# A change to a kernel

A Trainium2 kernel in raw Bass. Each change is traced through the code before it is run; then its result is given, and at the end why.

## The inputs

From the reference program:

~~~python
D_MODEL = 1024
BATCH = 1
SEQ = 512
DEPTH = 1
CHUNK = 64
N_FOX_HEADS = 8
N_SB_HEADS = 8
HEAD_DIM = D_MODEL // (N_FOX_HEADS + N_SB_HEADS)
FOX_WIDTH = N_FOX_HEADS * HEAD_DIM
SB_WIDTH = N_SB_HEADS * HEAD_DIM
MIX_WIDTH = FOX_WIDTH + SB_WIDTH
PROJ_DIM = 3 * FOX_WIDTH + N_FOX_HEADS + 3 * SB_WIDTH
Q_BLOCK = 128
N_EXPERTS = 32
TOP_K = 4
D_FF = D_MODEL
SWIGLU_LIMIT = 7.0
SWIGLU_ALPHA = 1.702
MOE_BLOCK = 128
RMS_EPS = 1e-5
kernel_name = "hymba_fox_stickbreaking_moe_block"
_drawn_inputs = setup_inputs
def setup_inputs(seed: int = 0) -> dict:
    key = jax.random.key(seed)
    ks = jax.random.split(key, 16)
    nrm = jax.random.normal
    L = DEPTH
    x = nrm(ks[0], (BATCH, SEQ, D_MODEL), jnp.float32)
    norm1_g = 1.0 + 0.02 * nrm(ks[1], (L, D_MODEL), jnp.float32)
    w_in = nrm(ks[2], (L, D_MODEL, PROJ_DIM), jnp.float32) * D_MODEL ** -0.5
    b_f = jnp.linspace(1.0, 5.0, N_FOX_HEADS, dtype=jnp.float32)[None, :] + 0.1 * nrm(ks[3], (L, N_FOX_HEADS), jnp.float32)
    g_fox = 1.0 + 0.02 * nrm(ks[4], (L, FOX_WIDTH), jnp.float32)
    g_sb = 1.0 + 0.02 * nrm(ks[5], (L, SB_WIDTH), jnp.float32)
    w_out = nrm(ks[6], (L, MIX_WIDTH, D_MODEL), jnp.float32) * MIX_WIDTH ** -0.5
    norm2_g = 1.0 + 0.02 * nrm(ks[7], (L, D_MODEL), jnp.float32)
    w_router = nrm(ks[8], (L, D_MODEL, N_EXPERTS), jnp.float32) * D_MODEL ** -0.5
    b_router = 0.01 * nrm(ks[9], (L, N_EXPERTS), jnp.float32)
    w1 = nrm(ks[10], (L, N_EXPERTS, D_MODEL, 2 * D_FF), jnp.float32) * D_MODEL ** -0.5
    b1 = 0.01 * nrm(ks[11], (L, N_EXPERTS, 2 * D_FF), jnp.float32)
    w2 = nrm(ks[12], (L, N_EXPERTS, D_FF, D_MODEL), jnp.float32) * D_FF ** -0.5
    b2 = 0.01 * nrm(ks[13], (L, N_EXPERTS, D_MODEL), jnp.float32)
    norm_f_g = 1.0 + 0.02 * nrm(ks[14], (D_MODEL,), jnp.float32)
    return {"x": x, "norm1_g": norm1_g, "w_in": w_in, "b_f": b_f, "g_fox": g_fox,
            "g_sb": g_sb, "w_out": w_out, "norm2_g": norm2_g, "w_router": w_router,
            "b_router": b_router, "w1": w1, "b1": b1, "w2": w2, "b2": b2,
            "norm_f_g": norm_f_g}
def setup_inputs(seed=0):
    import zlib
    import numpy as np
    out = dict(_drawn_inputs(seed))
    spreads = {}
    factors = {'b1': 8.0, 'b2': 8.0, 'norm_f_g': 2.876}
    for name, (base, spread) in spreads.items():
        noise = np.random.default_rng([zlib.crc32(name.encode()), seed]).standard_normal(out[name].shape)
        drawn = base * np.exp(spread * noise) if base else spread * noise
        out[name] = __import__('jax').numpy.asarray(drawn.astype(out[name].dtype))
    for name, factor in factors.items():
        out[name] = (out[name] * factor).astype(out[name].dtype)
    return out
~~~

## The kernel

This version passes the check below. Parts that the changes do not touch are left out, as marked.

~~~python
import concourse.bass as bass
from concourse import mybir
from contextlib import ExitStack
F32 = mybir.dt.float32
F32R = mybir.dt.float32r
BF16 = mybir.dt.bfloat16
I32 = mybir.dt.int32
U32 = mybir.dt.uint32
ACT = mybir.ActivationFunctionType
ALU = mybir.AluOpType
AX = mybir.AxisListType
P = 128
D = 1024
KT = D // P
S = 512
TT = S // P
NH = 8
HD = 64
# ... lines 19 to 23 left out
ALPHA = 1.702
MASKED = -1e30
BANK = 512
SLOT = 2048
SLOTS = 12
PIECE = 1024
STAGES = 4
PAIRS = 4
STICK = PAIRS * TT
STEPS = 2 * STICK
OVER = S * TOPK // P - 1
ITEMS = E + OVER
TILES = 24
W_IN_LOADS, W_OUT_LOADS = 12, 4
W_IN_PIECES, W_OUT_PIECES = TILES, KT
MOE0 = W_IN_PIECES + W_OUT_PIECES
OPROJ_PIECES = W_OUT_PIECES
W1P, W2P = 2 * KT, KT
# ... lines 42 to 72 stand in the diff
    w_in_d, w_out_d, w_router_d = w_in[0], w_out[0], w_router[0]
    w1_d = w1[0].rearrange("e (k p) n -> e k p n", p=P)
    w2_d = w2[0].rearrange("e (k p) n -> e k p n", p=P)
    with ExitStack() as ctx:
        def sb(name, shape, dt=F32):
            return ctx.enter_context(nc.sbuf_tensor(name, shape, dt))
        def sem(name):
            return ctx.enter_context(nc.semaphore(name))
        tn_d = nc.dram_tensor("tn_scratch", (S, D), F32, kind="Internal").ap()
        x2_d = nc.dram_tensor("x2_scratch", (S, D), F32, kind="Internal").ap()
        y_d = nc.dram_tensor("y_scratch", (S * TOPK, D), F32, kind="Internal").ap()
        ring = sb("ring", [P, SLOTS * SLOT])
        ring_at = nc.sbuf_base - 4 * SLOTS * SLOT
        stage_hi = sb("stage_hi", [P, STAGES, PIECE], F32R)
        stage_lo = sb("stage_lo", [P, STAGES, PIECE], F32R)
        act_hi = sb("act_hi", [P, KT * S], F32R)
        act_lo = sb("act_lo", [P, KT * S], F32R)
        qk = sb("qk", [P, 16, S])
# ... lines 91 to 93 left out
        identF = sb("identF", [P, P])
# ... lines 95 to 100 left out
        before = sb("before", [P, P], BF16)
# ... lines 102 to 116 left out
        def in_slot(name, shape, dt, z, first=0):
            return over(name, shape, dt, ring_at + 4 * (z * SLOT + first))
        hT_hi = act_hi[:].rearrange("p (k t) -> p k t", k=KT)
        hT_lo = act_lo[:].rearrange("p (k t) -> p k t", k=KT)
        wo_hi = act_hi[:].rearrange("p (k n) -> p k n", k=4)
        wo_lo = act_lo[:].rearrange("p (k n) -> p k n", k=4)
        xT_hi = act_hi[:, 0:D].rearrange("p (k s) -> p k s", k=KT)
        xT_lo = act_lo[:, 0:D].rearrange("p (k s) -> p k s", k=KT)
        aT_hi = act_hi[:, D:2 * D].rearrange("p (k s) -> p k s", k=KT)
        aT_lo = act_lo[:, D:2 * D].rearrange("p (k s) -> p k s", k=KT)
        def slot(z):
            return ring[:, z * SLOT:(z + 1) * SLOT]
        sp_hi = in_slot("sp_hi", [P, 2, 1280], F32R, 0)
        sp_lo = in_slot("sp_lo", [P, 2, 1280], F32R, 0, 2560)
        lbuf = in_slot("lbuf", [P, 2, 2, BANK], F32, 0, 5120)
        sel_raw = in_slot("sel_raw", [P, NH, P], F32, 0)
        pt_hi = in_slot("pt_hi", [P, 2, 13, P], F32R, 0)
        pt_lo = in_slot("pt_lo", [P, 2, 13, P], F32R, 0, 26 * P)
        f_sum = in_slot("f_sum", [P, S], F32, 3, 1024)
        f_neg = in_slot("f_neg", [P, S], F32, 3, 1536)
        av_hi = in_slot("av_hi", [P, 2, 2, BANK], F32R, 4)
        av_lo = in_slot("av_lo", [P, 2, 2, BANK], F32R, 5)
        wf_hi = in_slot("wf_hi", [P, KT, P], F32R, 4)
        g1b = in_slot("g1b", [P, D], F32, 4, 1024)
        wf_lo = in_slot("wf_lo", [P, KT, P], F32R, 5)
        sqjunk = in_slot("sqjunk", [P, D], F32, 5, 1024)
        fox_hi = in_slot("fox_hi", [P, 4, S], F32R, 4)
        fox_lo = in_slot("fox_lo", [P, 4, S], F32R, 5)
        stick_hi = in_slot("stick_hi", [P, 4, S], F32R, 6)
        stick_lo = in_slot("stick_lo", [P, 4, S], F32R, 7)
        xs_all = in_slot("xs_all", [P, TT, D], F32, 6)
        xs = [xs_all[:, t, :] for t in range(TT)]
        q_hi = over("q_hi", [P, 2, S], F32R, qk_at)
        q_lo = over("q_lo", [P, 2, S], F32R, qk_at + 4096)
        k_hi = over("k_hi", [P, 2, S], F32R, qk_at + 8192)
        k_lo = over("k_lo", [P, 2, S], F32R, qk_at + 12288)
        v_hi = over("v_hi", [P, 2, TT, P], F32R, qk_at + 16384)
        v_lo = over("v_lo", [P, 2, TT, P], F32R, qk_at + 20480)
        vT = over("vT", [P, S], F32, qk_at + 24576)
        c_all = over("c_all", [P, S], F32R, qk_at + 26624)
        sel8 = over("sel8", [P, NH, P], F32R, qk_at + 28672)
        pbuf = over("pbuf", [P, 2, 2, BANK], F32, room_at)
        tri_raw = over("tri_raw", [P, P], F32, room_at)
        one_raw = over("one_raw", [P, P], F32, room_at + 512)
        f_max = over("f_max", [P, S], F32, room_at + 8192)
        bias1 = over("bias1", [P, D], F32R, room_at)
# ... lines 163 to 168 left out
        x2 = [ring[:, 10 * SLOT + t * D:10 * SLOT + (t + 1) * D] for t in range(TT)]
# ... lines 170 to 175 left out
        b1raw = slot(9)[:, 0:D]
        b2raw = slot(9)[:, D:D + BANK]
        g2b = slot(8)[:, 0:D]
        small = slot(8)[:, D:2 * D]
# ... lines 180 to 187 left out
        bank = [zpair[i // 2][:, i % 2, :] for i in range(4)]
# ... lines 189 to 191 left out
        ss1, rs1, r1 = cols[:, 0:4], cols[:, 4:8], cols[:, 8:12]
# ... lines 193 to 200 left out
        epsc = cols[:, 92:93]
# ... lines 202 to 215 left out
        h_sq, h_rs, h_norm, h_turned, h_hi, h_lo = (sem(n) for n in ("h_sq", "h_rs", "h_norm", "h_turned", "h_hi", "h_lo"))
        proj_hi, proj_lo, vt_copied, v_turned = (sem(n) for n in ("proj_hi", "proj_lo", "vt_copied", "v_turned"))
# ... lines 218 to 221 left out
        loga_ready, a_ready, av_hi_r, av_lo_r, pvs_done = (sem(n) for n in ("loga_ready", "a_ready", "av_hi_ready", "av_lo_ready", "pvs_done"))
# ... lines 223 to 252 left out
        def piece_load(g):
            return load_of(g) if g < TILES else W_IN_LOADS + (g - TILES) // 2
        def piece_ap(g):
            raw = slot(w_slot(piece_load(g)))
            if g < TILES:
# ... lines 258 to 260 left out
        def piece_stage(stage, wo, g):
            if g < TILES:
                return stage[:, g % STAGES, :].rearrange("p (k n) -> p k n", k=KT)
            return stage[:, g % STAGES, :] if g < TILES + 4 else wo[:, g - TILES - 4, :]
# ... lines 265 to 283 left out
        def _(sp):
            for t in range(TT):
                sp.dma_start(xs[t], x_d[t * P:(t + 1) * P, :]).then_inc(x_in[t], 16)
# ... lines 287 to 312 left out
            for g in range(4):
                sp.dma_start(b1raw[32 * g:32 * g + 32, :], b1[0][:, g // 2 * D:(g // 2 + 1) * D]).then_inc(bias_in, 16)
# ... lines 315 to 323 left out
            def load_body(e_w1, e_w2, c, waits):
                z = (c + 8) % SLOTS
                if waits is not None:
# ... lines 327 to 364 left out
            def load_residual(signals):
                for t in range(TT):
                    sp.dma_start(ring[:, t * 5 * D:t * 5 * D + D], x2_d[t * P:(t + 1) * P, :]).then_inc(signals[t], 16)
# ... lines 368 to 401 left out
            for t in range(TT):
                o = t * 5 * D
                for j in range(TOPK):
                    sp.dma_start(ring[:, o + (j + 1) * D:o + (j + 2) * D],
                                 y_d.rearrange("(t j) d -> t j d", j=TOPK)[t * P:(t + 1) * P, j, :]).then_inc(fin_in[t][j + 1], 16)
            for t in range(TT):
                sp.wait_ge(fin_ready, t + 1)
                sp.dma_start(out_d[t * P:(t + 1) * P, :], ring[:, t * 5 * D:t * 5 * D + D]).then_inc(out_done, 16)
# ... lines 410 to 412 left out
        def _(pool):
# ... lines 414 to 417 left out
            def fill(ap, value):
                link(pool, "pool", nc.gpsimd.memset(ap, value))
            def choose(ap, pattern, op, fill_value, base, mult):
                return nc.gpsimd.affine_select(out=ap, in_=ap, pattern=pattern, compare_op=op, fill=fill_value,
# ... lines 422 to 430 left out
            fill(identF[:], 0.0)
            constant(choose(identF[:], [[-1, P]], ALU.not_equal, 1.0, 0, 1))
            constant(nc.gpsimd.memset(epsc, EPS))
            fill(bfc, 0.0)
            for g in range(4):
                pool.dma_start(bfc[32 * g:32 * g + NH, :], b_f.rearrange("a h -> h a"), allow_slow_non_contiguous=True).then_inc(vec_in, 16)
            fill(identB[:], 0.0)
            constant(choose(identB[:], [[-1, P]], ALU.not_equal, 1.0, 0, 1))
            fill(maskF, 0.0)
            constant(choose(maskF, [[-1, P]], ALU.is_ge, MASKED, 0, 1))
            fill(maskS, 0.0)
            constant(choose(maskS, [[1, P]], ALU.is_gt, MASKED, 0, -1))
            fill(before[:], 1.0)
            constant(choose(before[:], [[1, P]], ALU.is_gt, 0.0, 0, -1))
            constant(nc.gpsimd.memset(ones[:], 1.0))
            constant(nc.gpsimd.memset(onesB[:], 1.0))
            constant(count_up(iotas[:], [[1, P]], 0, 0))
            for g in range(4):
                constant(count_up(cols[32 * g:32 * g + 32, 62:63], [[0, 1]], 0, 1))
            constant(count_up(row1, [[TOPK * P, TT], [1, TOPK]], 1, TOPK))
            fill(tri_raw[:], -1.0)
            constant(choose(tri_raw[:], [[-1, P]], ALU.is_ge, 0.0, 0, 1))
            constant(nc.gpsimd.memset(one_raw[:], -1.0))
            fill(sel_raw[:], 0.0)
            for g in range(4):
                constant(choose(sel_raw[32 * g:32 * g + NH], [[-1, NH], [0, P]], ALU.not_equal, 1.0, 0, 1))
            constant(nc.gpsimd.memset(wf_hi[:].bitcast(F32), 0.0))
            constant(nc.gpsimd.memset(wf_lo[:].bitcast(F32), 0.0))
            bound, zero = pool.alloc_register("bound"), pool.alloc_register("nought")
            pool.reg_mov(zero, 0)
            def gather(i):
                if not (isinstance(i, int) and i == 0):
                    pool.wait_ge(x_turned, i)
                nc.gpsimd.tensor_copy(gidx[:], gtab[:, i:i + 1] if isinstance(i, int) else gtab[:, bass.ds(i, 1)]
                                      ).then_inc(idx_copied, 1)
                pool.wait_ge(idx_copied, i + 1)
                pool.reg_add(bound, zero, S - 1)
                nc.gpsimd.indirect_dma_start(out=gath, out_offset=None, in_=tn_d[:, :],
                                             in_offset=bass.IndirectOffsetOnAxis(ap=gidx[:, 0:1], axis=0),
                                             bounds_check=bound, oob_is_err=False).then_inc(gathered, 16)
            def scatter(i):
                pool.wait_ge(y_ready, i + 1)
                nc.gpsimd.tensor_copy(sidx[:], stab[:, i:i + 1] if isinstance(i, int) else stab[:, bass.ds(i, 1)]
                                      ).then_inc(sidx_copied, 1)
                pool.wait_ge(sidx_copied, i + 1)
                pool.reg_add(bound, zero, S * TOPK - 1)
# ... lines 477 to 494 left out
            with pool.If(n_over > 0):
                gather(E)
                gather(E + 1)
                with pool.Fori(E + 1, ITEMS - 1) as i:
                    gather(i + 1)
                    scatter(i - 1)
                for i in range(ITEMS - 2, ITEMS):
                    scatter(i)
            nc.gpsimd.memset(gidx[:], 0).then_inc(all_scattered, 1)
        @block.scalar
        def _(act):
            def hi(dst, src, wait_full, wait_used):
                if wait_full is not None:
                    act.wait_ge(*wait_full)
                if wait_used is not None:
                    act.wait_ge(used, wait_used)
                nc.scalar.copy(dst, src).then_inc(split_hi, 1)
            def hi_early(g):
# ... lines 513 to 534 stand in the diff
                        act.wait_ge(v_turned, p)
                    nc.scalar.copy(vT[:], b).then_inc(vt_copied, 1)
                    return
                if p >= 2:
                    act.wait_ge(scored, TT * (p - 1))
                nc.scalar.activation((k_hi if r else q_hi)[:, p % 2, :], b, ACT.Copy,
                                     scale=1.0 if r else HD ** -0.5).then_inc(proj_hi, 1)
            def v_evac(p):
                b = bank[4 + (3 * p + 2 + (p >= 1)) % 2]
                act.wait_ge(v_turned, p + 1)
                if p >= 2:
                    act.wait_ge(*((pvs_done, TT * (p - 1)) if p < 6 else (pvf_done, p - 5)))
                nc.scalar.copy(v_hi[:, p % 2], b.rearrange("p (t d) -> p t d", t=TT)).then_inc(proj_hi, 1)
            def forget_gate():
                act.wait_ge(f_steps, 2)
                nc.scalar.activation(f_neg[:], f_neg[:], ACT.Exp).then_inc(f_steps, 1)
                act.wait_ge(f_steps, 3)
                nc.scalar.activation(f_neg[:], f_neg[:], ACT.Ln, bias=1.0).then_inc(f_steps, 1)
            def softplus_tail(s):
# ... lines 554 to 559 left out
                nc.scalar.activation(l[:, :, 0:n], l[:, :, 0:n], ACT.Exp, scale=-1.0).then_inc(e_ready, 1)
                act.wait_ge(e_ready, s + 1)
                nc.scalar.activation(l[:, :, 0:n], l[:, :, 0:n], ACT.Ln, bias=1.0).then_inc(ln_ready, 1)
            def stick_exp(s):
# ... lines 564 to 567 left out
                nc.scalar.activation(pbuf[:, s % 2, :, 0:n], zpair[s % 2][:, :, 0:n], ACT.Exp).then_inc(a_ready, 1)
            def fox_exp(s):
# ... lines 570 to 576 left out
                for m in range(2):
                    ins = nc.scalar.activation(pbuf[:, b, m, 0:n], zpair[b][:, m, 0:n], ACT.Exp,
                                               bias=negmax[:, 2 * b + m:2 * b + m + 1],
# ... lines 580 to 590 left out
            def mix_evac(kind, c):
                hi_t = stick_hi if kind else fox_hi
                act.wait_ge(*((pvs_done, TT * (c + 1)) if kind else (pvf_done, c + 1)))
                for m in range(2):
                    half = slice(64 * m, 64 * m + 64)
                    nc.scalar.activation(hi_t[half, c, :], obank[m][half, :], ACT.Copy,
                                         scale=gmix[half, 4 * kind + c:4 * kind + c + 1]).then_inc(mix_hi, 1)
                if c == 0:
                    act.wait_ge(*((c_split, 2) if kind else (ssm_done, 1)))
                elif c > 1 or not kind:
                    act.wait_ge(sq_added, 3 * (1 - kind) + c - 1)
                for m in range(2):
                    half = slice(64 * m, 64 * m + 64)
                    dst = sq_new if c else sq_sum[kind]
                    nc.scalar.activation(dst[half, :], obank[m][half, :], ACT.Square).then_inc(mix_sq, 1)
            def scale_of_norm(kind):
                cs = slice(4 * kind, 4 * kind + 4)
                act.wait_ge(ssm_done, 2 - kind)
# ... lines 609 to 615 stand in the diff
            nc.scalar.copy(wf_hi[:].rearrange("p k (g c) -> p k g c", g=4)[:, :, :, 0:NH],
                           wfraw[:].unsqueeze(2).to_broadcast([P, KT, 4, NH])).then_inc(f_split, 1)
            hi_early(2)
            hi_early(3)
            proj_evac(0)
            hi_early(4)
            proj_evac(1)
            hi_early(5)
            proj_evac(2)
            def evacuate(at):
                for tile in range(2, TILES):
                    if tile > 2 and place(finish(tile)) == at:
                        proj_evac(tile)
                    if tile % 3 == 2 and place(turn_part(tile)) == at:
                        v_evac(tile // 3)
            for s in range(STEPS + 1):
                evacuate((s, True))
                if s > STICK and s % TT == 1 and s > STICK + TT:
                    mix_evac(0, (s - STICK - TT) // TT)
                if s < STICK:
                    softplus_tail(s)
                elif s < STEPS:
                    fox_exp(s)
                if 1 <= s <= STICK:
                    stick_exp(s - 1)
                elif s > STICK:
                    pt_evac(s - 1)
                for g in range(6, MOE0):
                    if split_step(g) == s:
                        hi_early(g)
                evacuate((s, False))
                if s == F_STEP + 1:
# ... lines 648 to 657 left out
            nc.scalar.preload_act_table_set("sqrt_and_others")
            for t in range(TT):
# ... lines 660 to 665 left out
                nc.scalar.activation(rs2[:, t:t + 1], ss2[:, t:t + 1], ACT.Sqrt, scale=1.0 / D, bias=epsc).then_inc(x2_rs, 1)
                act.wait_ge(lgT_done, t + 1)
                nc.scalar.copy(lgT[:, t * P:(t + 1) * P], bank[0][0:E, t * P:(t + 1) * P]).then_inc(lgT_copied, 1)
            nc.scalar.preload_act_table_set("natural_log_exp_and_others")
            act.wait_ge(exp4, 1)
            nc.scalar.activation(rt[:, 0:16], rt[:, 0:16], ACT.Exp).then_inc(exp4, 1)
            nc.scalar.preload_act_table_set("sigmoid_and_others")
            def hi_moe(j, z, turns, used_at):
                h = j % 2
                hi(stage_hi[:, j % STAGES, :], slot(z)[:, h * PIECE:(h + 1) * PIECE],
# ... lines 676 to 684 left out
            def sigmoid(t):
                act.wait_ge(clipped, 2 * t + 1)
                wait(act, act_made, t)
                nc.scalar.activation(sig, glu, ACT.Sigmoid, scale=ALPHA).then_inc(sig_done, 1)
            def y_evac(t, used_at):
# ... lines 690 to 692 left out
                for h in range(2):
                    ins = nc.scalar.activation(yout[:, h * BANK:(h + 1) * BANK], bank[4 + h][:], ACT.Copy,
                                               scale=wcol[:])
                ins.then_inc(y_ready, 1)
            def run_items(run):
# ... lines 698 to 701 left out
                for j in range(W1P):
                    if j == STAGES:
                        x_evac(q0)
                    z = moe_slot(j // 2)
                    if b == MOE0 and j < STAGES:
                        hi_moe(j, z, turns(z, T0 + 1), None)
                    else:
                        hi_moe(j, z, turns(z, T0 + 1), ub + j - STAGES + 1)
                sigmoid(q0)
                x_evac(q0 + 1)
                def body(r, first=False, last=False):
                    t = r + q0
                    for j in range(W1P + W2P):
# ... lines 715 to 717 left out
                        hi_moe(j, z, r * 16 + turns(z, k), r * 24 + (ub - 8 + j - STAGES + 1))
# ... lines 719 to 732 left out
                for j in range(W2P):
                    c = (24 * n - 8) // 2 + j // 2
                    z = moe_slot(c)
                    hi_moe(j, z, turns(z, T0 + c // SLOTS + 1), ub + 24 * n - 8 + j - STAGES + 1)
# ... lines 737 to 740 left out
            with act.If(n_over > 0):
                run_items(REST)
            for t in range(TT):
                act.wait_ge(fin_sum, t * 4 + 4)
                nc.scalar.activation(ring[:, t * 5 * D + D:t * 5 * D + 2 * D], ring[:, t * 5 * D:t * 5 * D + D],
                                     ACT.Square, accum_out=ss3[:, t:t + 1]).then_inc(fin_sq, 1)
                act.wait_ge(fin_sq, t + 1)
                nc.scalar.activation(rs3[:, t:t + 1], ss3[:, t:t + 1], ACT.Sqrt, scale=1.0 / D, bias=epsc).then_inc(fin_rs, 1)
        @block.vector
        def _(dve):
            def chained(ins):
                link(dve, "dve", ins)
            def loose(ins):
                count["dve"] += 1
                ins.then_inc(steps["dve"], 1)
            def lo(dst, src, hi_ap, g1):
                dve.wait_ge(split_hi, g1)
                nc.vector.tensor_tensor(dst, src, hi_ap.bitcast(F32), ALU.subtract).then_inc(split_lo, 1)
# ... lines 759 to 780 stand in the diff
                        dve.wait_ge(*((pvs_done, TT * (p - 1)) if p < 6 else (pvf_done, p - 5)))
                    nc.vector.tensor_tensor(v_lo[:, p % 2], b.rearrange("p (t d) -> p t d", t=TT),
                                            v_hi[:, p % 2].bitcast(F32), ALU.subtract).then_inc(proj_lo, 1)
                    return
                if p >= 2:
                    dve.wait_ge(scored, TT * (p - 1))
                h, l = (k_hi, k_lo) if r else (q_hi, q_lo)
                nc.vector.scalar_tensor_tensor(out=l[:, p % 2, :], in0=b, scalar=1.0 if r else HD ** -0.5,
                                               in1=h[:, p % 2, :].bitcast(F32), op0=ALU.mult, op1=ALU.subtract).then_inc(proj_lo, 1)
            def forget_gate(part):
                if part == 0:
                    dve.wait_ge(f_mm, 1)
                    nc.vector.tensor_scalar(f_sum[:], bank[5], bfc, None, ALU.add).then_inc(f_steps, 1)
                    dve.wait_ge(f_steps, 1)
                    nc.vector.scalar_tensor_tensor(out=f_neg[:], in0=f_sum[:], scalar=-1.0, in1=f_sum[:], op0=ALU.mult, op1=ALU.min).then_inc(f_steps, 1)
                    chained(nc.vector.tensor_scalar(f_max[:], f_sum[:], -1.0, 0.0, ALU.mult, ALU.max))
                elif part == 1:
                    dve.wait_ge(f_steps, 4)
# ... lines 799 to 836 left out
            def fox_scale(s):
                u, b, n = s - STICK, s % 2, (s % TT + 1) * P
                dve.wait_ge(p_ready, u + 1)
                chained(nc.vector.reciprocal(rinv[:, 2 * b:2 * b + 2], rsum[:, 2 * b:2 * b + 2]))
# ... lines 841 to 857 left out
                                                   scalar=gmix[half, 4 * kind + c:4 * kind + c + 1],
                                                   in1=hi_t[half, c, :].bitcast(F32), op0=ALU.mult, op1=ALU.subtract).then_inc(mix_lo, 1)
                if c:
                    if c > 1:
                        dve.wait_ge(sq_added, 3 * (1 - kind) + c - 1)
                    ins = nc.vector.tensor_tensor(sq_sum[kind][:], sq_sum[kind][:], sq_new[:], ALU.add).then_inc(sq_added, 1)
                    if c == PAIRS - 1:
                        dve.wait_ge(sq_added, 3 * (2 - kind))
                        dve.sem_inc(sq_summed, 1)
            def add_oproj(half, j, b):
                t, h = j // 2, j % 2
                dve.wait_ge(oproj, 8 * half + j + 1)
                if half:
                    dve.wait_ge(x2_add, j + 1)
                dst = x2[t][:, h * BANK:(h + 1) * BANK]
                o = 0 if half else 4
                nc.vector.scalar_tensor_tensor(out=dst, in0=b, scalar=rm[:, o + t:o + t + 1], in1=dst,
                                               op0=ALU.mult, op1=ALU.add).then_inc(x2_add, 1)
            for g in range(1, STAGES):
                lo_early(g)
                if g == 1:
                    dve.wait_ge(consts, 22)
                    nc.vector.tensor_copy(neg_tri[:], tri_raw[:]).then_inc(tri_ready, 1)
                    nc.vector.tensor_copy(neg_one[:], one_raw[:]).then_inc(tri_ready, 1)
                    nc.vector.tensor_copy(sel8[:], sel_raw[:]).then_inc(tri_ready, 1)
                    dve.wait_ge(f_split, 1)
                    nc.vector.tensor_tensor(wf_lo[:].rearrange("p k (g c) -> p k g c", g=4)[:, :, :, 0:NH],
                                            wfraw[:].unsqueeze(2).to_broadcast([P, KT, 4, NH]),
                                            wf_hi[:].bitcast(F32).rearrange("p k (g c) -> p k g c", g=4)[:, :, :, 0:NH],
                                            ALU.subtract).then_inc(f_split, 1)
            proj_lo_part(0)
            lo_early(4)
            proj_lo_part(1)
            lo_early(5)
            def lower(at):
                for tile in range(2, TILES):
                    if tile % 3 == 2:
                        if place(turn_part(tile)) == at:
                            proj_lo_part(tile)
                    elif place(finish(tile)) == at:
                        proj_lo_part(tile)
                for j in range(2 * TT):
                    if place(out_done_at(j)) == at:
# ... lines 901 to 904 left out
            for s in range(STEPS + 1):
# ... lines 906 to 908 left out
                elif s < STEPS:
# ... lines 910 to 918 left out
                for g in range(6, MOE0):
                    if split_step(g) == s:
                        lo_early(g)
                lower((s, False))
                if F_STEP <= s < F_STEP + 4 and s != F_STEP + 1:
                    forget_gate((0, None, 1, 2)[s - F_STEP])
# ... lines 925 to 932 left out
            def normalise(t):
                dve.wait_ge(x2_rs, t + 1)
                nc.vector.reciprocal(r2[:, t:t + 1], rs2[:, t:t + 1]).then_inc(r2_ready, 1)
# ... lines 936 to 988 left out
            with nc.allow_low_precision(reason="the sum of at most one 1 and zeros is exact"):
# ... lines 990 to 1015 left out
            chained(nc.vector.reciprocal(sumw, sumw))
# ... lines 1017 to 1051 left out
            def lo_moe(j, z, at):
                h = j % 2
                lo(stage_lo[:, j % STAGES, :], slot(z)[:, h * PIECE:(h + 1) * PIECE], stage_hi[:, j % STAGES, :], at)
# ... lines 1055 to 1089 left out
            def run_items(run):
# ... lines 1091 to 1093 left out
                for j in range(W1P):
                    if j == STAGES:
# ... lines 1096 to 1142 left out
            def final(t):
                acc = ring[:, t * 5 * D:t * 5 * D + D]
                dve.wait_ge(fin_rs, t + 1)
                chained(nc.vector.reciprocal(r3[:, t:t + 1], rs3[:, t:t + 1]))
                nc.vector.scalar_tensor_tensor(out=acc, in0=acc, scalar=r3[:, t:t + 1], in1=gfb, op0=ALU.mult,
                                               op1=ALU.mult).then_inc(fin_ready, 1)
            for t in range(TT):
                o = t * 5 * D
                acc = ring[:, o:o + D]
                for j in range(TOPK):
                    if j == 0:
                        dve.wait_ge(fin_in[t][0], 16)
                    dve.wait_ge(fin_in[t][j + 1], 16)
                    nc.vector.tensor_tensor(acc, acc, ring[:, o + (j + 1) * D:o + (j + 2) * D], ALU.add).then_inc(fin_sum, 1)
                    dve.wait_ge(fin_sum, 4 * t + j + 1)
                if t >= 1:
                    final(t - 1)
            final(TT - 1)
        @block.tensor
        def _(pe):
            def three(dst, w_hi, w_lo, m_hi, m_lo, start, stop):
                pe.matmul(dst, w_hi, m_hi, start=start, stop=False)
                pe.matmul(dst, w_hi, m_lo, start=False, stop=False)
                return pe.matmul(dst, w_lo, m_hi, start=False, stop=stop)
            pe.wait_ge(consts, 1)
# ... lines 1168 to 1187 stand in the diff
                if k == KT - 1:
                    mm.then_inc(used, 1)
# ... lines 1190 to 1196 stand in the diff
            def turn_v(p):
                b = bank[4 + (3 * p + 2 + (p >= 1)) % 2]
                pe.wait_ge(vt_copied, p + 1)
                for t in range(TT):
                    mm = pe.transpose(b[:, t * P:(t + 1) * P], vT[:, t * P:(t + 1) * P], identF[:])
                mm.then_inc(v_turned, 1)
            def z_scores(s):
                p, i = divmod(s, TT)
                j, n, zb, b = TT - 1 - i, (i + 1) * P, bank[2 * (s % 2):2 * (s % 2) + 2], p % 2
                if s >= 2:
                    pe.wait_ge(a_ready, s - 1)
                if i == 0:
                    pe.wait_ge(proj_lo, 3 * p + 2)
                for m in range(2):
                    pe.matmul(zb[m][:, 0:P], identB[:], maskS, start=True, stop=False, skip_group_check=True)
                for w, x in ((k_hi, q_hi), (k_hi, q_lo), (k_lo, q_hi)):
                    for m in range(2):
                        half = slice(64 * m, 64 * m + 64)
                        mm = pe.matmul(zb[m][:, 0:n], w[half, b, j * P:(j + 1) * P], x[half, b, j * P:S],
                                       start=False, stop=w is k_lo, skip_group_check=True)
                mm.then_inc(scored, 1)
            def log_a(s):
                i, zb = s % TT, bank[2 * (s % 2):2 * (s % 2) + 2]
                pe.wait_ge(sp_ready, s + 1)
                for v in range(i + 1):
                    o, w = P * v * (v + 1) // 2, P * (v + 1)
                    for m in range(2):
                        for part in (sp_hi, sp_lo):
                            mm = pe.matmul(zb[m][:, (i + 1) * P - w:(i + 1) * P], (neg_tri if v == i else neg_one)[:], part[:, m, o:o + w],
                                           start=False, stop=v == i and part is sp_lo, skip_group_check=True)
                mm.then_inc(loga_ready, 1)
            def pv_stick(s):
# ... lines 1229 to 1231 left out
                if i == 0:
                    pe.wait_ge(proj_lo, 3 * p + 3)
                    if p:
                        pe.wait_ge(mix_lo, 2 * p)
                for m in range(2):
                    for w, x in ((v_hi, av_hi), (v_hi, av_lo), (v_lo, av_hi)):
                        mm = pe.matmul(obank[m][:, j * P:S], w[:, p % 2, j, :], x[:, b, m, 0:n],
                                       start=i == 0 and w is v_hi and x is av_hi, stop=i == TT - 1 and w is v_lo, skip_group_check=True)
                mm.then_inc(pvs_done, 1)
            def scores(s):
# ... lines 1242 to 1247 left out
                if i == 0:
                    pe.wait_ge(proj_lo, 3 * ph + 2)
# ... lines 1250 to 1263 left out
            def turn_p(s):
                u, i, b = s - STICK, s % TT, s % 2
                pe.wait_ge(ps_ready, u + 1)
                for m in range(2):
                    for kb in range(i + 1):
                        mm = pe.transpose(bank[2 * b + m][:, kb * P:(kb + 1) * P], pbuf[:, b, m, kb * P:(kb + 1) * P], identF[:])
                mm.then_inc(pt_turned, 1)
            def pv_fox(c):
                ph = PAIRS + c
                pe.wait_ge(pt_lo_r, TT * (c + 1))
                pe.wait_ge(proj_lo, 3 * ph + 3)
# ... lines 1275 to 1277 left out
                for kb in range(TT):
                    for m in range(2):
                        for w, x in ((v_hi, pt_hi), (v_hi, pt_lo), (v_lo, pt_hi)):
                            mm = pe.matmul(obank[m][:, kb * P:S], w[:, ph % 2, kb, :],
                                           x[:, m, 4 * kb:3 * kb + TT, :].rearrange("p i q -> p (i q)"),
                                           start=kb == 0 and w is v_hi and x is pt_hi, stop=kb == TT - 1 and w is v_lo, skip_group_check=True)
# ... lines 1284 to 1291 left out
            def out_stick(j, c):
                t, h = j // 2, j % 2
                b = bank[4 + (j + 1) % 2]
                if c == 0:
                    if j < 2:
                        pe.wait_ge(proj_lo, TILES - 1 + j)
                    else:
                        pe.wait_ge(x2_add, j - 1)
                if j == 0:
                    pe.wait_ge(split_lo, W_IN_PIECES + c + 1)
                ts, hs = slice(t * P, (t + 1) * P), slice(h * BANK, (h + 1) * BANK)
                mm = three(b, stick_hi[:, c, ts], stick_lo[:, c, ts], stage_hi[:, c, hs], stage_lo[:, c, hs], c == 0, c == 3)
                if c == 3:
                    mm.then_inc(oproj, 1)
            def fox_block(j, pieces=range(4)):
                t, h = j // 2, j % 2
                ts, hs = slice(t * P, (t + 1) * P), slice(h * BANK, (h + 1) * BANK)
                for c in pieces:
                    mm = three(fbank[j], fox_hi[:, c, ts], fox_lo[:, c, ts], wo_hi[:, c, hs], wo_lo[:, c, hs], c == 0, c == 3)
                    if c == 3:
                        mm.then_inc(oproj, 1)
            for tile in range(3):
                for k in range(KT):
# ... lines 1315 to 1321 stand in the diff
                else:
                    scores(s)
                for part in range(PARTS):
                    q = PARTS * s + part
                    if part == 1 and 1 <= s <= STICK:
                        log_a(s - 1)
                    if part == 1 and s > STICK:
# ... lines 1329 to 1344 stand in the diff
                if s == STICK + 3:
                    sums(1)
                if s > STICK + 3 and s % TT == 0:
                    pv_fox((s - STICK) // TT - 1)
            pe.wait_ge(split_lo, MOE0 - 1)
            pe.wait_ge(mix_lo, 2 * (2 * PAIRS - 1))
            pe.wait_ge(pt_lo_r, STICK - 1)
            fox_block(0, range(3))
            turn_p(STEPS - 1)
            fox_block(1, range(3))
            pe.wait_ge(x2_add, 2 * TT)
            fox_block(2, range(3))
            pv_fox(PAIRS - 1)
            fox_block(3, range(3))
            pe.wait_ge(split_lo, MOE0)
            pe.wait_ge(mix_lo, 4 * PAIRS)
            for j in range(4):
                fox_block(j, (3,))
            sums(0)
            def turn_x2(j):
                pe.wait_ge(x2_add, 2 * TT + j + 1)
                t, h = j // 2, j % 2
                for k in range(4):
                    mm = pe.transpose(fbank[j][:, k * P:(k + 1) * P], x2[t][:, (4 * h + k) * P:(4 * h + k + 1) * P], identF[:])
# ... lines 1369 to 1397 left out
            for t in range(TT):
                mm = pe.transpose(bank[1][:, t * E:(t + 1) * E], lgT[:, t * P:(t + 1) * P], identF[0:E, 0:E])
# ... lines 1400 to 1414 left out
            def turn_x(t):
                pe.wait_ge(gathered, t * 16 + 16)
                for k in range(KT):
                    mm = pe.transpose(bank[6 + k // 4][:, k % 4 * P:(k % 4 + 1) * P], gath[:, k * P:(k + 1) * P], identF[:])
                mm.then_inc(x_turned, 1)
            def turn_a(t):
                pe.wait_ge(act_made, t + 1)
                for k in range(KT):
                    mm = pe.transpose(bank[6 + k // 4][:, k % 4 * P:(k % 4 + 1) * P], lin[:, k * P:(k + 1) * P], identF[:])
# ... lines 1424 to 1437 left out
            def multiply(j, at, T_hi, T_lo, k, b0, stop):
                pe.wait_ge(split_lo, at)
                for (w, m) in ((T_hi, stage_hi), (T_hi, stage_lo), (T_lo, stage_hi)):
                    for h in range(2):
                        mm = pe.matmul(bank[b0 + h][:], w[:, k, :], m[:, j % STAGES, h * BANK:(h + 1) * BANK],
                                       start=False, stop=stop and w is T_lo)
# ... lines 1444 to 1483 left out
def kernel(**inputs):
# ... lines 1485 to 1493 left out
    out = nc.dram_tensor("out", (1, S, D), F32, kind="ExternalOutput").ap()
# ... lines 1495 to 1497 left out
~~~

## The check

Each version is built for the chip and then run in the instruction-level simulator with its race detector on. The run must end, and the outputs must be finite and agree with the reference within bounds. A version can fail by a data race, a semaphore race, a deadlock, NaN or inf, wrong values, a read of memory that it has not written, or a refusal by the build. The simulator fills memory that was never written with NaN and refuses most reads of bytes that still belong to an earlier tile.

## Change 1, to the kernel above

~~~diff
--- before.py
+++ after.py
@@ -42,31 +42,36 @@
 EMPTY = 8192.0
 SPLIT = W1P + W2P
 PARTS = 3
-FILL_STEPS = STEPS - TT
+LATE = STEPS - TT
 FILLS = KT * (1 + TILES - 3)
-F_STEP = 1
+OUT_FILLS = 4 * 2 * TT
+LEAD = 6
+F_AT = 5
+F_STEP = 2
 def load_of(tile):
     p, r = divmod(tile, 3)
     return 3 * (p // 2) + r
 def w_slot(n):
     return (10, 11, 8, 9)[n % 4]
+def streamed(q):
+    return 0 if q < 0 else LEAD + (q + 1) * (FILLS + OUT_FILLS - LEAD) // (PARTS * STEPS)
 def filled(q):
-    return (q + 1) * FILLS // (PARTS * FILL_STEPS)
+    return min(FILLS, streamed(q))
 def finish(tile):
     if tile < 3:
         return -1
-    return next(q for q in range(PARTS * FILL_STEPS) if filled(q) >= KT * (tile - 1))
+    return next(q for q in range(PARTS * STEPS) if filled(q) >= KT * (tile - 2 + (tile >= F_AT)))
 def place(q):
     return (q // PARTS + 1, True) if q % PARTS == 2 else (q // PARTS, False)
 def turn_part(tile):
     q = finish(tile)
     return q + 2 if q % PARTS == 0 else q + 1
 def split_step(g):
-    return place(finish(g - STAGES))[0] if g < TILES + 4 else FILL_STEPS + (g - TILES - 4) // 2
+    return place(finish(g - STAGES))[0] if g < TILES + 4 else LATE + (g - TILES - 4) // 2
 def out_filled(q):
-    return (q + 1) * 32 // (PARTS * TT)
+    return max(0, streamed(q) - FILLS)
 def out_done_at(j):
-    return PARTS * FILL_STEPS + next(q for q in range(PARTS * TT) if out_filled(q) > 4 * j + 3)
+    return next(q for q in range(PARTS * STEPS) if out_filled(q) > 4 * j + 3)
 def build(nc, x, norm1_g, w_in, b_f, g_fox, g_sb, w_out, norm2_g, w_router, b_router, w1, b1, w2, b2,
           norm_f_g, out):
     x_d, out_d = x[0], out[0]
@@ -513,22 +518,34 @@
                 n = piece_load(g)
                 free = None if g < STAGES else g - STAGES + 1 if g < TILES + 4 else TILES
                 hi(piece_stage(stage_hi, wo_hi, g), piece_ap(g), (full[w_slot(n)], 16 * (n // 4 + 1)), free)
+            nc.scalar.preload_act_table_set("natural_log_exp_and_others")
             act.wait_ge(consts, 2)
-            for t in range(TT):
+            def h_scale(t):
                 act.wait_ge(x_in[t], 16)
                 nc.scalar.activation(sqjunk, xs[t], ACT.Square, accum_out=ss1[:, t:t + 1]).then_inc(h_sq, 1)
-                act.wait_ge(h_sq, t + 1)
-                nc.scalar.activation(rs1[:, t:t + 1], ss1[:, t:t + 1], ACT.Sqrt, scale=1.0 / D, bias=epsc).then_inc(h_rs, 1)
-            for j in range(2 * TT):
+                act.wait_ge(h_sq, 2 * t + 1)
+                nc.scalar.activation(rs1[:, t:t + 1], ss1[:, t:t + 1], ACT.Ln, scale=1.0 / D, bias=epsc).then_inc(h_sq, 1)
+                act.wait_ge(h_sq, 2 * t + 2)
+                nc.scalar.activation(r1[:, t:t + 1], rs1[:, t:t + 1], ACT.Exp, scale=-0.5).then_inc(h_rs, 1)
+            def h_cast(j):
                 t, h = j // 2, j % 2
                 act.wait_ge(h_turned, j + 1)
                 nc.scalar.copy(hT_hi[:, 4 * h:4 * h + 4, t * P:(t + 1) * P],
-                               bank[4 + j % 4][:].rearrange("p (k t) -> p k t", k=4)).then_inc(h_hi, 1)
-                if j == 3:
-                    hi_early(0)
+                               bank[j].rearrange("p (k t) -> p k t", k=4)).then_inc(h_hi, 1)
+            h_scale(0)
+            h_scale(1)
+            h_cast(0)
+            h_cast(1)
+            h_scale(2)
+            h_scale(3)
+            for j in range(2, 6):
+                h_cast(j)
+            hi_early(0)
+            h_cast(6)
+            h_cast(7)
             def proj_evac(tile):
                 p, r = divmod(tile, 3)
-                b = bank[4 + (tile + (tile >= 3)) % 2]
+                b = bank[4 + (tile + (tile >= F_AT)) % 2]
                 act.wait_ge(used, tile + 1)
                 if r == 2:
                     if p:
@@ -609,7 +626,6 @@
                 nc.scalar.activation(rsm[:, cs], bank[7][:, cs], ACT.Ln, scale=1.0 / HW, bias=epsc).then_inc(ms_read, 1)
                 act.wait_ge(ms_read, 2 - kind)
                 nc.scalar.activation(rm[:, cs], rsm[:, cs], ACT.Exp, scale=-0.5).then_inc(rsm_ready, 1)
-            nc.scalar.preload_act_table_set("natural_log_exp_and_others")
             hi_early(1)
             act.wait_ge(vec_in, 128)
             act.wait_ge(consts, 22)
@@ -759,22 +775,30 @@
             def lo_early(g):
                 lo(piece_stage(stage_lo, wo_lo, g), piece_ap(g), piece_stage(stage_hi, wo_hi, g), g + 1)
             dve.wait_ge(g1_in, 16)
-            for t in range(TT):
+            def h_scaled(t):
                 dve.wait_ge(h_rs, t + 1)
-                chained(nc.vector.reciprocal(r1[:, t:t + 1], rs1[:, t:t + 1]))
                 nc.vector.scalar_tensor_tensor(out=xs[t], in0=xs[t], scalar=r1[:, t:t + 1], in1=g1b,
                                                op0=ALU.mult, op1=ALU.mult).then_inc(h_norm, 1)
-            for j in range(2 * TT):
+            def h_rest(j):
                 t, h = j // 2, j % 2
                 dve.wait_ge(h_hi, j + 1)
                 a = (slice(None), slice(4 * h, 4 * h + 4), slice(t * P, (t + 1) * P))
-                nc.vector.tensor_tensor(hT_lo[a], bank[4 + j % 4][:].rearrange("p (k t) -> p k t", k=4),
+                nc.vector.tensor_tensor(hT_lo[a], bank[j].rearrange("p (k t) -> p k t", k=4),
                                         hT_hi[a].bitcast(F32), ALU.subtract).then_inc(h_lo, 1)
-                if j == 3:
-                    lo_early(0)
+            h_scaled(0)
+            h_scaled(1)
+            h_rest(0)
+            h_rest(1)
+            h_scaled(2)
+            h_scaled(3)
+            for j in range(2, 6):
+                h_rest(j)
+            lo_early(0)
+            h_rest(6)
+            h_rest(7)
             def proj_lo_part(tile):
                 p, r = divmod(tile, 3)
-                b = bank[4 + (tile + (tile >= 3)) % 2]
+                b = bank[4 + (tile + (tile >= F_AT)) % 2]
                 dve.wait_ge(proj_hi, tile + 1)
                 if r == 2:
                     if p >= 2:
@@ -1168,20 +1192,18 @@
             for j in range(2 * TT):
                 t, h = j // 2, j % 2
                 pe.wait_ge(h_norm, t + 1)
-                if j >= 4:
-                    pe.wait_ge(h_lo, j - 3)
                 for k in range(4):
-                    mm = pe.transpose(bank[4 + j % 4][:, k * P:(k + 1) * P], xs[t][:, (4 * h + k) * P:(4 * h + k + 1) * P], identF[:])
+                    mm = pe.transpose(bank[j][:, k * P:(k + 1) * P], xs[t][:, (4 * h + k) * P:(4 * h + k + 1) * P], identF[:])
                 mm.then_inc(h_turned, 1)
             pe.wait_ge(h_lo, 2 * TT)
             def project(tile, k):
-                b = bank[4 + (tile + (tile >= 3)) % 2]
+                b = bank[4 + (tile + (tile >= F_AT)) % 2]
                 if k == 0:
                     pe.wait_ge(split_lo, tile + 1)
-                    if tile == 4:
+                    if tile == F_AT + 1:
                         pe.wait_ge(f_steps, 1)
                     elif tile >= 2:
-                        pe.wait_ge(proj_lo, {2: 1, 3: 3}.get(tile, tile - 1))
+                        pe.wait_ge(proj_lo, tile if tile == F_AT else tile - 1)
                 ks = slice(k * P, (k + 1) * P)
                 mm = three(b, stage_hi[:, tile % STAGES, ks], stage_lo[:, tile % STAGES, ks],
                            hT_hi[:, k, :], hT_lo[:, k, :], k == 0, k == KT - 1)
@@ -1190,7 +1212,7 @@
             def forget_logits(k):
                 if k == 0:
                     pe.wait_ge(f_split, 2)
-                    pe.wait_ge(proj_lo, 2)
+                    pe.wait_ge(proj_lo, F_AT - 1)
                 mm = three(bank[5], wf_hi[:, k, :], wf_lo[:, k, :], hT_hi[:, k, :], hT_lo[:, k, :], k == 0, k == KT - 1)
                 if k == KT - 1:
                     mm.then_inc(f_mm, 1)
@@ -1315,7 +1337,8 @@
                     project(tile, k)
             pe.wait_ge(consts, 22)
             pe.wait_ge(tri_ready, 3)
-            fill = [(None, k) for k in range(KT)] + [(tile, k) for tile in range(3, TILES) for k in range(KT)]
+            order = [*range(3, F_AT), None, *range(F_AT, TILES)]
+            fill = [(tile, k) for tile in order for k in range(KT)]
             for s in range(STEPS):
                 if s < STICK:
                     z_scores(s)
@@ -1329,16 +1352,13 @@
                         turn_p(s - 1)
                     if part == 2 and 2 <= s < STICK + 2:
                         pv_stick(s - 2)
-                    if s < FILL_STEPS:
-                        for tile, k in fill[filled(q - 1):filled(q)]:
-                            if tile is None:
-                                forget_logits(k)
-                            else:
-                                project(tile, k)
-                    else:
-                        o = q - PARTS * FILL_STEPS
-                        for x in range(out_filled(o - 1), out_filled(o)):
-                            out_stick(x // 4, x % 4)
+                    for tile, k in fill[filled(q - 1):filled(q)]:
+                        if tile is None:
+                            forget_logits(k)
+                        else:
+                            project(tile, k)
+                    for x in range(out_filled(q - 1), out_filled(q)):
+                        out_stick(x // 4, x % 4)
                     for p in range(2 * PAIRS):
                         if turn_part(3 * p + 2) == q:
                             turn_v(p)
~~~

### Trace

1. The hunks, in diff order.
 - Constants: `FILL_STEPS` becomes `LATE`. `streamed`, `LEAD = 6`, `F_AT = 5` and `F_STEP = 2` appear, and fills plus output products are paced over all 96 parts.
 - ACT prologue: `r1` by Ln and Exp, `h_sq` counts two per tile, `h_scale`/`h_cast` are interleaved, and banks become `bank[j]`.
 - `proj_evac`, `proj_lo_part`, `project`: the bank parity switch moves from tile 3 to `F_AT`.
 - ACT: the later table preload goes.
 - DVE prologue: the reciprocal goes and the order is interleaved.
 - PE: the `h_lo` wait inside the turn loop goes, and the waits of `project` and `forget_logits` change.
 - PE: `order` puts the forget gate after tiles 3 and 4, and the fills and `out_stick` run in one loop.

2. Prologue semaphores. `h_scale(0)` raises `h_sq` to 1 (Square) and 2 (Ln), with waits of 1 and 2; for t=3 the waits are 7 and 8. Exp raises `h_rs` to t+1, and DVE waits `h_rs >= t + 1` before using `r1`. exp(-0.5 ln(v)) is the inverse root and epsc keeps v positive. `epsc` is the second constant, which `act.wait_ge(consts, 2)` covers. Every ACT value read back has a wait, so this closes.

3. Can the removed `h_lo` wait let PE overwrite a bank? Eight turns now use `bank[0]` to `bank[7]` once each. The first reuse follows `pe.wait_ge(h_lo, 2 * TT)`. `bank[4+]` already takes `.rearrange` in `v_evac`, so the operand form is valid. PE turns j=0..3 need `h_norm` 2, and DVE runs `h_scaled(0)` and `(1)` before `h_rest(0)`, so no cycle forms. `hi_early(0)` between casts 5 and 6 depends only on a load; `lo_early(0)` has the same place. Closed.

4. Projection banks. Tiles 0 to 4 take 4,5,4,5,4; forget takes 5; tile 5 takes 4, tile 6 takes 5, tile 7 takes 4. Waits: tile 2 `proj_lo` 1, tile 3 2, tile 4 3, forget 4, tile 5 5, tile 6 `f_steps` 1, tile 7 6. Each names the previous user of that bank. `turn_v(1)` gives 4+(5+1)%2 = 4, the bank of tile 5. Closed.

5. Pacing: FILLS = 8·22 = 176, OUT_FILLS = 32, and streamed(q) = 6 + (q+1)·202//96. For q=0..9 this gives 8,10,12,14,16,18,20,22,24,27; q=80 gives 176; q=95 gives 208. So finish(3)=0, finish(4)=4, forget fills 16..23 run over q=5..8, finish(5)=12 and finish(23)=80.
 At q=0 tile 3 projects, then `turn_v(0)`. At (0, False) ACT does `v_evac(0)` then `proj_evac(3)`, so the counts stay in order. `hi_early(7)` at step 0 waits `used` 4, raised by tile 3 at q=0, which needs only `proj_lo` 2 and `split_lo` 4. No cycle there.

6. Forget gate steps: `f_mm` rises at q=8, which is step 2, part 2. DVE part 0 stands at the end of step 2, ACT at step 3, DVE parts 1 and 2 at steps 4 and 5. That agrees with `F_STEP = 2`. The arithmetic schedule of the results is consistent.

7. The forget gate's operands: does anything overwrite `wf_hi` before the moved products read it? The views are `wf_hi = in_slot("wf_hi", [P, KT, P], F32R, 4)` and `av_hi = in_slot("av_hi", [P, 2, 2, BANK], F32R, 4)`; `wf_lo` and `av_lo` share slot 5 in the same way. `wf_hi` holds floats 0..1023 of slot 4. `av_hi[:, 0]` holds the same floats 0..1023. For s=0, n=128, so `av_hi` covers floats 0..127 (m=0) and 512..639 (m=1). Those are `wf_hi[:, 0]` and `wf_hi[:, 4]`.

8. When is `av_hi` for s=0 made? `log_a(0)` is issued at step 1 part 1 (q=4) and raises `loga_ready`. `stick_exp(0)` is an ACT instruction of step 1 and raises `a_ready`; the split into `av_hi` and `av_lo` follows, on lines left out. It must end before `pv_stick(0)`, issued at step 2 part 2, before the fills of q=8, since that multiplies `x[:, b, m, 0:n]` from both.
 Before the change the forget fills were the first eight: (q+1)·176//84 reaches 8 at q=3, before `log_a(0)` at q=4. The Trainium skill's TensorE page says MATMULs start and complete in program order, so `loga_ready` 1 implied that all forget products were finished. The overlay was safe through that chain.

9. After the change, q=4 issues `log_a(0)` and the last of tile 4. Forget k=0,1 come at q=5, k=2,3 at q=6, k=4,5 at q=7, k=6,7 at q=8. All follow `log_a(0)`. `forget_logits` waits `f_split` 2 and `proj_lo` 4; neither follows a write of `av_hi`. The writer chain `loga_ready` → `a_ready` → `av_hi` contains no forget product any more. So the write of floats 0..127 is unordered with the read at q=5, and the write of 512..639 with the read at q=7. `z_scores(2)`, between, waits `a_ready` 1, which orders the exp but not the split after it.

10. Could a left-out wait on `f_mm` shield the write? `f_mm` rises only with k=7 at q=8, and in that part `pv_stick(0)` comes first on the PE queue, needing `av_hi`. A wait on `f_mm` before that split would then stall PE for ever, and the old order had no use for it. Neither possibility gives a clean run, and the printed lines favour the unordered one.

11. Remaining places. `f_sum` begins at slot 3 offset 1024, just where `lbuf` ends (5120+2048 = 7168 = 3·2048+1024), and `f_max` lies behind the 8192 bytes of `pbuf`: no overlap. `out_stick(0, 0)` at q=81 uses bank 5 and waits `proj_lo` 23, tile 22's bank; j=1 waits 24. `hi_early(28..31)` waits `used` 24 at steps 28 and 29, after tile 23 at q=80. These close; the SP waits for reloads are left out.

12. Forecast: the slot 4 and 5 overlay is the first fault met, around steps 1 and 2. The attention split writes over forget weights that PE has yet to read, with no semaphore between them. Wrong forget logits could follow, but the race detector should report the unordered accesses first. A deadlock would need an unseen wait and is less likely.

Verdict before the run: it fails with a data race (chance of passing: 5 in 100).

### Result

The version failed with a data race.

~~~text
RaceCondition: Single-core race (core 0)
WRITE(av_hi_57) without proper synchronization with prior op READ(wf_hi_59) which is PE instruction #178, but this WRITE is only synchronized with PE instructions through #170.
Prior Instruction I-4118 :  PE Matmult out=[dt.float32@bank5_set:[[512, 128], [1, 512]]] in=[dt.float32r@act_lo_set:[[4096, 128], [1, 512]], dt.float32r@wf_hi_59_set:[[1024, 128], [1, 128]]] start_tensor_calc=False stop_tensor_calc=False tile_size=(128, 128) tile_position=(0, 0) 
Current Instruction I-2361 : DVE TensorCopy wait:S[a_ready]>=1 out=[dt.float32r@av_hi_57_set:[[2048, 128], [512, 2], [1, 128]]] in=[dt.float32@pbuf_77_set:[[2048, 128], [512, 2], [1, 128]]]  update:S[av_hi_ready]++1
~~~

## Trying a fix

Step 9 found it: the DVE write of `av_hi`, after `a_ready` 1, is ordered only through PE #170, while forget product #178 still reads `wf_hi`. `F_AT = 5` put those products behind `log_a(0)`. `F_AT = 3` restores them before it, covering `wf_lo` too; `F_STEP` must follow.

~~~diff
--- before.py
+++ after.py
@@ -47,6 +47,6 @@
 OUT_FILLS = 4 * 2 * TT
 LEAD = 6
-F_AT = 5
-F_STEP = 2
+F_AT = 3
+F_STEP = 1
 def load_of(tile):
     p, r = divmod(tile, 3)
~~~

All eight forget products now fall at q=0, before `log_a(0)` at q=4. Tile 3 takes bank 4 after `proj_lo` 3; tile 4 starts at q=5 and waits `f_steps` 1, which DVE raises ending step 1, needing PE only through q=4; `F_STEP = 2` would deadlock there. The streamed tail, with `out_stick` from q=81 and left-out reload waits, remains untested and could hide a second fault; passing is more likely than not. Chance of passing: 72 in 100.

The patched version passed the check.

The pass confirms that forget products issued before `log_a(0)` end the race, and that the paced tail runs clean. It cures the fault for both overlays, but gives up part of the change: the forget gate again precedes tiles 3 and 4. That `F_STEP = 2` would deadlock rests on left-out DVE lines and was not run. Nor was the patched version run on a chip.

## Why change 1 failed

The rule, from the message: a write and another access of the same SBUF bytes race when nothing orders them. Before the change the overlay was protected only by issue order: the forget fills stood ahead of `log_a(0)`, whose increment starts the chain to the write. The Trainium skill's overview calls unsynced concurrent access to the same memory a real hazard, so a chip could compute wrong forget logits (not run).

The trace in hindsight. The forecast of the trace was right. Steps 7 to 9 decided it. Steps 8 and 10 rested on left-out lines, the split after `stick_exp(0)` and a possible wait on `f_mm`; the message shows the split as a DVE copy whose only listed wait is on `a_ready`. The pair at k=4, q=7, is likely but not named by the message. Step 11's pacing of the tail, which the race had left untested, passed in the patched version.

To carry over. When work is moved later in one engine's order, list the bytes it reads that another instruction writes, and the bytes it writes that another instruction accesses, through whatever view, and check that each such pair is still ordered.
